# A change to a kernel

A Trainium2 kernel in raw Bass. Each change is traced through the code before it is run; then its result is given, and at the end why.

## The inputs

From the reference program:

~~~python
D_MODEL = 1024
BATCH = 1
SEQ = 512
DEPTH = 1
HEAD_DIM = 64
ATTN_HEADS = 8
ATTN_W = ATTN_HEADS * HEAD_DIM
CONV_W = 256
MEM_HEADS = 4
MEM_W = MEM_HEADS * HEAD_DIM
MIX_W = ATTN_W + CONV_W + MEM_W
N_MEM = 256
DILATED_PATTERNS = ((128, 1), (512, 4), (2048, 16))
ROPE_THETA = 500000.0
ROT_DIM = HEAD_DIM // 4
CONV_K = 31
FFN_CONV_K = 3
D_FF = 2816
IN_COLS = 3 * ATTN_W + 2 * CONV_W + MEM_W
SPLITS = (ATTN_W, 2 * ATTN_W, 3 * ATTN_W, 3 * ATTN_W + 2 * CONV_W)
NORM_EPS = 1e-6
NEG_INF = -1e30
DEPTH_2 = 2
FOX_HEADS = 8
NSA_HEADS = 8
NSA_KV_HEADS = 2
NSA_GROUP = NSA_HEADS // NSA_KV_HEADS
CMP_BLOCK = 32
CMP_STRIDE = 16
CMP_HIDDEN = 4 * HEAD_DIM
SEL_BLOCK = 64
SEL_TOPK = 16
WINDOW = 512
Q_BLOCK = 128
ROPE_DIM = HEAD_DIM // 4
D_FF_2 = 4 * D_MODEL
RMS_EPS = 1e-6
FORGET_BIAS_INIT = 3.0
FORCE_SCORE = 1e6
NEG_BIG = -1e30
FOX_W = FOX_HEADS * HEAD_DIM
NSA_W = NSA_HEADS * HEAD_DIM
KV_W = NSA_KV_HEADS * HEAD_DIM
D_IN = sum(SPLITS_2)
def setup_inputs(seed=0):
    out = dict(first_inputs(seed))
    for name, value in second_inputs(seed + 1).items():
        if name != "x":
            out[name + "_2"] = value
    return out
def setup_inputs(seed=0):
    import zlib
    import numpy as np
    out = dict(_drawn_inputs(seed))
    spreads = {}
    factors = {'mix_norm_g': 6.98,
     'mem_norm_g': 8.0,
     'q_norm_g': 8.0,
     'k_norm_g': 8.0,
     'mq_norm_g': 8.0,
     'mk_norm_g': 8.0,
     'conv_dw_b': 4.167,
     'conv_ln_g': 6.126,
     'conv_ln_b': 7.287,
     'ffn_norm_g': 3.717,
     'ffn_dw_b': 3.722,
     'norm_mix_2': 7.44,
     'b_forget_2': 5.378,
     'cmp_pos_2': 8.0,
     'cmp_b1_2': 8.0,
     'cmp_b2_2': 8.0,
     'norm_mlp_2': 3.831,
     'norm_final_2': 2.867}
    for name, (base, spread) in spreads.items():
        noise = np.random.default_rng([zlib.crc32(name.encode()), seed]).standard_normal(out[name].shape)
        drawn = base * np.exp(spread * noise) if base else spread * noise
        out[name] = __import__('jax').numpy.asarray(drawn.astype(out[name].dtype))
    for name, factor in factors.items():
        out[name] = (out[name] * factor).astype(out[name].dtype)
    return out
~~~

## The kernel

This version passes the check below. Parts that the changes do not touch are left out, as marked.

~~~python
import numpy as np
import concourse.bass as bass
from concourse import mybir
from contextlib import ExitStack
P = 128
S = 512
D = 1024
DC = D // P
HD = 64
NMEM = 256
CONV_K, CONV_W = 31, 256
HALO = CONV_K // 2
FF1, FF2 = 2816, 4096
LAYERS = 2
CMP_LEN, CMP_STEP = 32, 16
NCMP = (S - CMP_LEN) // CMP_STEP + 1
EPS = 1e-6
BIG = 1e30
TT = S // P
RING = 3
# ... lines 21 to 45 left out
def build(nc, xT, memT, positions, wstream, params, fconst, bconst, lncount, trig2, out):
# ... lines 47 to 50 left out
    with ctx:
        KIB = 1024
        base = 16512
        def at(name, shape, dtype, offset):
            return nc.alloc_sbuf_tensor_at(name, [P, *shape], dtype, offset=base + offset)
        def sem(name):
            return ctx.enter_context(nc.semaphore(name))
# ... lines 58 to 64 left out
        R = 84 * KIB
        T = R + 88 * KIB
# ... lines 67 to 69 left out
        qm = at("qm", [2, S], f32, R + 32 * KIB)
        km = at("km", [2, NMEM], f32, R + 36 * KIB)
# ... lines 72 to 84 left out
        cos1 = at("cos1", [S], f32, R + 79 * KIB)
        sin1 = at("sin1", [S], f32, R + 81 * KIB)
        mem_x = at("mem_x", [DC, NMEM], f32, R)
        mn_hi = at("mn_hi", [DC, NMEM], f32r, R + 51 * KIB)
        mn_lo = at("mn_lo", [DC, NMEM], f32r, R + 59 * KIB)
# ... lines 90 to 96 stand in the diff
        hid1_lo = at("hid1_lo", [22, S], f32r, R + 44 * KIB)
        qa = at("qa", [4, S], f32, R)
        ka = at("ka", [4, S], f32, R + 8 * KIB)
        va = at("va", [TT, 512], f32, R + 24 * KIB)
        qb = at("qb", [4, S], f32, R + 32 * KIB)
        ksw = at("ksw", [2, S], f32, R + 40 * KIB)
# ... lines 103 to 113 left out
        cprob = at("cprob", [8, 32], f32, R + 63 * KIB)
        cprobT = at("cprobT", [TT, 256], f32, R + 84 * KIB)
# ... lines 116 to 124 stand in the diff
        mx_hi, mx_lo = mx[:, :, 0, :], mx[:, :, 1, :]
        ya_hi = at("ya_hi", [4, S], f32r, R + 68 * KIB)
# ... lines 127 to 134 left out
        ri = at("ri", [S], f32, T + 6 * KIB)
        tmp = at("tmp", [3, S], f32, T + 8 * KIB)
        t1 = at("t1", [S], f32, T + 14 * KIB)
# ... lines 138 to 144 left out
        Q = T + 16 * KIB
# ... lines 146 to 151 left out
        neg_g = at("neg_g", [2], f32, Q)
# ... lines 153 to 158 left out
        ident, rot, headmean, mean1024, mean256 = (fc[:, i * P:(i + 1) * P] for i in range(5))
# ... lines 160 to 166 left out
        def pcol(name, i=0, n=1):
            a = PAR[name][0] + i
            return par[:, a:a + n]
        ps = [ctx.enter_context(nc.psum_tensor(f"bank{i}", [P, S], f32)) for i in range(8)]
        w_loaded = [sem(f"w_loaded{i}") for i in range(RING)]
        wake_set, zero_set, w_rounded, w_split, blocks_done = sem("wake_set"), sem("zero_set"), sem("w_rounded"), sem("w_split"), sem("blocks_done")
        x_loaded = [sem(f"x_loaded{n}") for n in range(4)]
        mem_loaded, par_loaded, mask_loaded, pos_loaded, lnc_loaded = (
            sem(n) for n in ("mem_loaded", "par_loaded", "mask_loaded", "pos_loaded", "lnc_loaded"))
        norm_sq, norm_sum, norm_rt, norm_hi, norm_lo = (
            sem(n) for n in ("norm_sq", "norm_sum", "norm_rt", "norm_hi", "norm_lo"))
# ... lines 178 to 191 stand in the diff
        scored, row_min, row_exp, row_sum, p_scaled, p_turned, p_kept, pv_done = (
            sem(n) for n in ("scored", "row_min", "row_exp", "row_sum", "p_scaled", "p_turned", "p_kept",
                             "pv_done"))
        conv_taps, ln_sum, ln_centred, ln_sq, ln_rt, ln_full, ln_hi, ln_lo = (
            sem(n) for n in ("conv_taps", "ln_sum", "ln_centred", "ln_sq", "ln_rt", "ln_full", "ln_hi", "ln_lo"))
        ln_ri, ln_row = sem("ln_ri"), sem("ln_row")
        o_hi, o_lo = sem("o_hi"), sem("o_lo")
# ... lines 199 to 201 left out
        fg_turned, fg_abs, fg_exp, fg_log, fg_cum, fg_parts = (
# ... lines 203 to 211 left out
        tiles, taken = [], {"act": 0, "dve": 0, "w1": 0}
# ... lines 213 to 216 left out
        def tile(kind, i, block, n, bank=None):
            who = TAKER[kind]
            taken[who] += 1
            tiles.append((kind, i, block, n, len(tiles) % 4 if bank is None else bank, who, taken[who]))
            return len(tiles) - 1
        IN1 = []
        for n, (kind, i) in enumerate(IN1_ORDER):
# ... lines 224 to 229 stand in the diff
        OUT1 = [tile("add", m, B_OUT1 + m, 1) for m in range(DC)]
        UP1 = [tile(("fg", "fu")[i % 2], i // 2, B_UP1 + i, 1) for i in range(44)]
        DN1 = [tile("add", m, B_DOWN1 + DOWN1_BLOCKS * m, DOWN1_BLOCKS) for m in range(DC)]
        HEAD2 = [("gate", 0), ("kz", 0), ("cmp", 0), ("kz", 1), ("cmp", 1), ("kz", 2), ("kz", 3)]
        TURN2 = [[("qr", i) for i in range(4)], [("kr", 0), ("kr", 1), ("v", 4), ("v", 5)],
                 [("v", i) for i in range(4)], [("cp", i) for i in range(4)]]
# ... lines 236 to 252 left out
                ph[f"down{half}"] = [tile("add", m, u + 16 + 2 * m, 2) for m in range(DC)]
            LIN.append(ph)
        def idx_of_rope(t):
            return tiles[t][1] + (4 if tiles[t][0] == "kr" else 0)
        def filled(t):
            return tiles[t][2] + tiles[t][3]
        def took(t):
            return {"act": act_took, "dve": dve_took, "w1": w1_took}[tiles[t][5]], tiles[t][6]
# ... lines 261 to 274 left out
        NORM_G = {0: "mix_g", 1: "mem_g", 2: "ffn_g", 3: "norm_mix0", 4: "norm_mlp0", 5: "norm_mix1",
# ... lines 276 to 288 left out
        def width(u):
            kind, _, t = units[u][:3]
# ... lines 291 to 302 left out
        def output(u):
            kind, h, t = units[u][:3]
            cols_ = slice(t * P, (t + 1) * P)
# ... lines 306 to 309 left out
        def group_output(u):
            _, h, t = units[u][:3]
            t2 = units[u + 2][2]
            both, row = ((ya_hi, ya_lo), h // 2) if units[u][0] == "fox" else ((yn_hi, yn_lo), h % 4)
# ... lines 314 to 330 left out
        def _(sp):
# ... lines 332 to 337 left out
            def load(slot, b, unsplit_before=False):
                if unsplit_before:
                    sp.wait_ge(blocks_done, b + (1 - RING))
                else:
                    sp.wait_ge(w_split, b + (1 - RING))
                sp.dma_start(w_raw[:, slot, :], wstream[b]).then_inc(w_loaded[slot], 16)
            for b in range(RING, SINES_AT):
                load(b % RING, b)
            sp.wait_ge(trig_packed, 1)
# ... lines 347 to 354 stand in the diff
                    load(b0 % RING, b0, unsplit_before=True)
                    b0 += 1
# ... lines 357 to 371 left out
        def _(pool):
# ... lines 373 to 394 left out
            def scale_gate(l):
                b = GATE_BLOCK[l]
                slot = b % RING
# ... lines 398 to 402 left out
                g_ = pcol(NORM_G[3 + 2 * l], 0, DC)
                nc.gpsimd.tensor_tensor(gate_weights(slot).rearrange("p (c n) -> p c n", n=32), w_, bass.AP(g_.tensor, g_.offset, [g_.ap[0], [1, DC], [0, 32]]),
                                        ALU.mult).then_inc(w_split, 1)
            for n, (b0, b1) in enumerate(RUNS):
# ... lines 407 to 412 left out
                if b1 < NBLOCKS:
                    with pool.Fori(0, 4) as turn:
                        for j in range(6):
                            slot, loads = (b1 + j) % RING, turn * 2 + ((b1 + j) // RING + 1)
# ... lines 417 to 424 left out
        def _(pe):
            last_on_bank = {}
            def linear(t, hi, lo, cols_, chunks, ready=None, first_chunk=0, last=True, base=0, part=None):
                kind, i, block_, n, bank, _, _ = tiles[t]
# ... lines 429 to 481 left out
            def linear_gate(t, n):
                _, _, block_, _, bank, _, _ = tiles[t]
# ... lines 484 to 497 left out
            def linear_w1(t, half):
                _, n, block_, _, bank, _, _ = tiles[t]
# ... lines 500 to 520 left out
            def norm_mean_half(n, part, cols_=S):
# ... lines 522 to 530 left out
                src = (sq if n != 1 else sqm)[:, last, :] if part else (acc if n != 1 else accm)[:, :]
# ... lines 532 to 548 left out
            def linear_pair(ta, tb, ready, n=None):
                for c in range(DC):
                    linear(ta, hn_hi, hn_lo, S, DC, ready, part=(c, c + 1))
                    linear(tb, hn_hi, hn_lo, S, DC, part=(c, c + 1))
                    if n is not None and c == 3:
                        norm_rows(n)
            def turn_tile(src, bank, n, rows=P):
                for t in range(n):
# ... lines 557 to 572 stand in the diff
                    _, h, t = units[u][:3]
                    w = width(u)
                    if u - u0 < 4:
                        pe.wait_ge(*freed[u - u0])
                    elif in_place(u - 4):
# ... lines 578 to 582 left out
                for u in range(i, i + n):
                    _, h, t = units[u][:3]
# ... lines 585 to 606 left out
            def values(j):
                kind, _, t = units[j][:3]
# ... lines 609 to 747 left out
            for i in range(len(IN1) + 2):
                if i < len(IN1):
                    t = IN1[i]
                    if tiles[t][0] in ("km", "vm"):
                        linear(t, mn_hi, mn_lo, NMEM, DC, (norm_lo, DC) if tiles[t][:2] == ("km", 0) else None)
# ... lines 753 to 776 left out
                if 0 <= i - 1 < len(IN1):
                    t = IN1[i - 1]
                    w = tokens(t)
                    if t in QK:
                        pe.wait_ge(qk_sq, QK[t] + 1)
                        if QK[t]:
                            pe.wait_ge(qk_ri, QK[t])
                        for c in range(w // P):
# ... lines 785 to 793 stand in the diff
                            pe.wait_ge(v_kept, TURNED[t])
                        else:
                            pe.wait_ge(norm_acc, 2 * (DC - 2))
                        turn_tile(vt1[:, TURNED[t] % 2, :], 6, w // P).then_inc(v_turned, 1)
                if 0 <= i - 2 < len(IN1) and IN1[i - 2] in QK:
                    t = IN1[i - 2]
# ... lines 800 to 811 left out
            for t in OUT1[0:2]:
                linear(t, mix_hi, mix_lo, S, DC, part=(4, DC))
# ... lines 814 to 816 left out
            for t in UP1[2:]:
# ... lines 818 to 824 stand in the diff
                on_bank = {tiles[t][4]: t for t in jobs}
# ... lines 826 to 839 stand in the diff
                        turn_tile(sq[:, v_done % 2, :], 6, TT).then_inc(v_turned, 1)
                        v_done += 1
                for i in range(len(jobs) + 2):
                    if i == 0:
                        pe.wait_ge(mask_loaded, 16)
                    if i < len(jobs) and tiles[jobs[i]][0] == "w1":
# ... lines 846 to 863 left out
                    elif i < len(jobs) - 1 and i > 2 and tiles[jobs[i - 1]][0] == "w1":
# ... lines 865 to 875 left out
                        if tiles[jobs[i - 2]][0] == "w1":
                            linear_w1(jobs[i - 2], 1)
                    if 0 <= i - 1 < len(jobs) and not (i < len(jobs) and tiles[jobs[i]][0] == "w1"):
# ... lines 879 to 888 left out
                    if i == 15:
                        pe.wait_ge(*took(ph["cmp"][1]))
                        for g in range(2):
                            for f in range(2):
                                mm = nc.tensor.matmul(ps[4][:, g * NCMP:(g + 1) * NCMP], pcol(f"w2_k{l}", f * P, P),
                                                      hidc[:, 0, f, g * NCMP:(g + 1) * NCMP], start=f == 0, stop=f == 1)
# ... lines 895 to 901 stand in the diff
                        pe.wait_ge(*took(ph["cmp"][3]))
                        pe.wait_ge(v_kept, v_done)
# ... lines 904 to 949 left out
        def _(act):
            A = nc.scalar.activation
# ... lines 952 to 1011 left out
            def exp_row(u):
                kind, w = units[u][0], width(u)
                act.wait_ge(row_min, u + 1)
                src = srow[:, u % 4, :] if kind == "b1" else s_bank(u)[:, 0:w]
                k = col_of(u)
                ins = A(exponentials(u), src, ACT.Exp, scale=-1.0, bias=cols[:, 0, k:k + 1], accum_out=cols[:, 1, k:k + 1])
                if kind not in GATED:
                    ins.then_inc(row_exp, 1)
                else:
                    ins.then_inc(row_sum, 1)
                    act.wait_ge(row_sum, sum(1 for v in units[:u + 1] if v[0] in GATED))
                    _, h, t = units[u][:3]
# ... lines 1024 to 1069 left out
            def compressed_exp(u0, t):
# ... lines 1071 to 1074 left out
                A(cprob[:, :, 0:NCMP], crow[:, 0:8 * NCMP].rearrange("p (h n) -> p h n", h=8), ACT.Exp,
                  scale=-1.0).then_inc(c_exp, 1)
# ... lines 1077 to 1082 stand in the diff
            norm_first_squares(0, x)
            act.wait_ge(mem_loaded, 16)
            norm_first(1, mem_x, mn_hi)
            norm_first_root(0)
# ... lines 1087 to 1093 stand in the diff
                        act.wait_ge(ln_centred, c + 1)
                        A(sqc[:, c, :], conv_acc[:, c, :], ACT.Square).then_inc(ln_sq, 1)
                    act.wait_ge(ln_sum, 2)
                    A(lnr[:, :], ps[3][:, 0:TT], ACT.Sqrt, bias=pcol("eps")).then_inc(ln_rt, 1)
                    exp_row(0)
                if i == len(IN1):
# ... lines 1100 to 1107 left out
                if i < len(IN1):
                    t = IN1[i]
                    kind, idx, _, _, bank = tiles[t][:5]
                    w = tokens(t)
                    if kind == "gg":
                        act.wait_ge(rs_applied, SCALED[t])
                        if idx:
                            act.wait_ge(*took(IN1[0]))
                        A(tmp[:, 2, :], ps[bank][:, :], ACT.Sigmoid).then_inc(act_took, 1)
                    elif t in QK:
                        e = QK[t]
                        act.wait_ge(blocks_done, filled(t))
# ... lines 1120 to 1136 stand in the diff
                        if TURNED[t] >= 2:
                            act.wait_ge(v_turned, TURNED[t] - 1)
                        A(vt1[:, TURNED[t] % 2, 0:w], ps[bank][:, 0:w], ACT.Copy).then_inc(act_took, 1)
                if 1 <= i:
                    t = IN1[i - 1]
                    kind, idx = tiles[t][:2]
                    w = tokens(t)
                    if t in QK:
# ... lines 1145 to 1150 stand in the diff
                        if e:
                            act.wait_ge(qk_row, e)
                        else:
                            act.wait_ge(*took(IN1[2]))
                        col = cols[:, 1, half]
                        A(tmp[:, 2, 0:w].rearrange("p (n d) -> p n d", d=HD),
                          bass.AP(col.tensor, col.offset, [col.ap[0], [1, n8], [0, HD]]), ACT.Copy).then_inc(qk_wide, 1)
                    if t in TURNED:
# ... lines 1159 to 1163 left out
                        for c in range(w // P):
                            d = v1[:, c, idx * P:(idx + 1) * P] if kind == "v" else vm[:, c, idx * P:(idx + 1) * P]
                            at_ = c if kind == "v" else TT + c
                            ins = A(d, ps[6][:, c * P:(c + 1) * P], ACT.Copy, scale=cols[:, 2, at_:at_ + 1])
# ... lines 1168 to 1175 left out
            for j in range(22 + 1):
                for k in range(2):
                    if j < 22:
# ... lines 1179 to 1183 left out
                        A(yrow[:, (2 * j + k) % 4, :], ps[tiles[t][4]][:, :], ACT.Identity, scale=pcol("ffn_w", 3 * ch + 1),
                          bias=pcol("ffn_b", ch)).then_inc(ff_lin, 1)
                    p_ = j - 1
                    if p_ >= 0 and k == 0:
                        act.wait_ge(*took(UP1[2 * p_]))
                        A(yrow[:, (2 * p_) % 4, :], yrow[:, (2 * p_) % 4, :], ACT.Silu).then_inc(ff_silu, 1)
# ... lines 1190 to 1196 stand in the diff
                act.dma_start(cs2[:, :, :], trig2).then_inc(trig2_loaded, 16)
                jobs = ph["in"]
                for i in range(len(jobs) + 1):
# ... lines 1200 to 1208 stand in the diff
                            A(ka[:, idx, :], src[:, :], ACT.Copy).then_inc(act_took, 1)
                        elif kind == "v":
                            vi = v_done + V_SEQ[idx]
                            act.wait_ge(v_turned, vi - 1)
                            A(sq[:, vi % 2, :], src[:, :], ACT.Copy).then_inc(act_took, 1)
# ... lines 1214 to 1223 stand in the diff
                            for g in range(2):
                                A(cmp_t[0:64, g, :], src[64 * g:64 * g + 64, :], ACT.Copy)
                                ins = A(cmp_t[64:128, g, 0:S - 1], src[64 * g:64 * g + 64, 1:S], ACT.Copy)
                            ins.then_inc(act_took, 1)
                    if i >= 1:
                        t = jobs[i - 1]
                        kind, idx = tiles[t][:2]
# ... lines 1231 to 1235 left out
                    if i >= 2 and tiles[jobs[i - 2]][0] == "w1" and tiles[jobs[i - 2]][1] % 2:
                        t = jobs[i - 2]
                        kv = tiles[t][1] // 2
                        act.wait_ge(blocks_done, filled(t))
                        A(w1sum[:, :], ps[7][:, kv * 256:(kv + 1) * 256], ACT.Copy).then_inc(w1_kept, 1)
                        act.wait_ge(w1_folded, 2 * l + kv + 1)
                        for f in range(2):
                            a_ = P + (2 * kv + f) * 2 * NCMP
                            A(hidc[:, kv, f, :], ps[4][:, a_:a_ + 2 * NCMP], ACT.Gelu_apprx_tanh,
                              bias=pcol(f"b1_{'kv'[kv]}{l}", f)).then_inc(w1_took, 1)
# ... lines 1246 to 1252 stand in the diff
                    act.wait_ge(mix_full, DC * l + m + 1)
                    A(mx_hi[:, m, :], tmp[:, m % 3, :], ACT.Copy, scale=0.5).then_inc(mix_rounded, 1)
                norm_ahead(4 + 2 * l, ph["out"])
                for half in range(2):
                    for i, t in enumerate(ph[f"up{half}"]):
                        n = 22 + 32 * l + 16 * half + i
                        act.wait_ge(*took(t))
# ... lines 1260 to 1271 left out
        def _(dve):
            V = nc.vector
            chain = [0]
            def link(ins):
                chain[0] += 1
                ins.then_inc(dve_chain, 1)
                dve.wait_ge(dve_chain, chain[0])
# ... lines 1279 to 1292 left out
            def scale(t):
                dve.wait_ge(blocks_done, filled(t))
                bank = ps[tiles[t][4]]
# ... lines 1296 to 1478 left out
            ang, turns, red = (angle[:, i, :] for i in range(3))
# ... lines 1480 to 1485 left out
            for c_ in (C1, C2, C3):
                link(V.scalar_tensor_tensor(out=ang, in0=turns, scalar=-c_, in1=ang, op0=ALU.mult, op1=ALU.add))
            link(V.tensor_scalar(turns, ang, np.pi / 2, None, ALU.add))
            link(V.tensor_scalar(red, turns, PI, -TWO_PI, ALU.is_gt, ALU.mult))
# ... lines 1490 to 1495 stand in the diff
            for i in range(len(IN1) + 2):
                if i == 4:
                    for c in range(1, DC - 1):
                        norm_add(1, c, NMEM)
                if i == 6:
                    dve.wait_ge(trig_ready, 128)
# ... lines 1502 to 1512 left out
                if i < len(IN1) and tiles[IN1[i]][0] == "gg":
# ... lines 1514 to 1518 left out
                    dve.wait_ge(*took(IN1[i]))
                    dve.wait_ge(rs_applied, SCALED[IN1[i]])
                    V.tensor_tensor(conv_in[:, c, HALO:HALO + S], ps[tiles[IN1[i - 1]][4]][:, :], tmp[:, 2, :],
                                    ALU.mult).then_inc(dve_took, 1)
                if 0 <= i - 1 < len(IN1) and IN1[i - 1] in QK:
# ... lines 1524 to 1538 stand in the diff
                    dve.wait_ge(qk_sum, e + 1)
                    if e >= 2:
                        dve.wait_ge(qk_wide, e - 1)
                    var, tall = ps[4][:, 16:16 + n8], ps[4][:, 32:32 + n8]
                    V.tensor_tensor(var.rearrange("p (t h) -> p t h", h=2), ps[4][:, 0:n8].rearrange("p (t h) -> p t h", h=2),
                                    bass.AP(extra.tensor, extra.offset, [extra.ap[0], [1, n8 // 2], [0, 2]]),
                                    ALU.add).then_inc(qk_var, 1)
# ... lines 1546 to 1551 left out
                    V.scalar_tensor_tensor(out=cols[:, 1, half], in0=tall, scalar=1.5, in1=cols[:, 1, half],
                                           op0=ALU.add, op1=ALU.mult).then_inc(qk_ri, 1)
                if 0 <= i - 2 < len(IN1) and IN1[i - 2] in QK:
                    t = IN1[i - 2]
                    kind, idx = tiles[t][:2]
# ... lines 1557 to 1577 stand in the diff
                V.tensor_tensor(mix_lo[:, 4 + c, :], lny[:, c, :], mix_hi[:, 4 + c, :].bitcast(f32),
                                ALU.subtract).then_inc(ln_lo, 1)
# ... lines 1580 to 1582 left out
            for j in range(22 + 1):
                for k in range(2):
# ... lines 1585 to 1592 left out
                    if p_ >= 0 and k == 1:
                        dve.wait_ge(ff_full, p_ + 1)
                        dve.wait_ge(ff_hi, p_ + 1)
                        V.tensor_tensor(hid1_lo[:, p_, :], tmp[:, p_ % 3, :], hid1_hi[:, p_, :].bitcast(f32),
                                        ALU.subtract).then_inc(ff_lo, 1)
                    if j < 22:
                        t = UP1[2 * j + k]
                        ch, y, src = j + 22 * k, yrow[:, (2 * j + k) % 4, :], ps[tiles[t][4]]
                        dve.wait_ge(ff_lin, 2 * j + k + 1)
                        link(V.scalar_tensor_tensor(out=y[:, 1:S], in0=src[:, 0:S - 1], scalar=pcol("ffn_w", 3 * ch),
                                                    in1=y[:, 1:S], op0=ALU.mult, op1=ALU.add))
# ... lines 1604 to 1646 stand in the diff
                        dve.wait_ge(cmp_out, 2 * l + 2)
                        a_ = PAR[f"b2_v{l}"][0]
                        for r in range(4):
                            ins = V.tensor_tensor(vbd[32 * r:32 * r + NCMP, :, r * HD:(r + 1) * HD],
                                                  ps[6][0:NCMP, 0:P].rearrange("p (g d) -> p g d", g=2),
                                                  par[0:NCMP, a_:a_ + P].rearrange("p (g d) -> p g d", g=2), ALU.add)
# ... lines 1653 to 1655 left out
                    if i < len(jobs) and tiles[jobs[i]][0] == "cp":
# ... lines 1657 to 1667 left out
                    if i < len(jobs) and tiles[jobs[i]][0] == "cmp":
                        kv = tiles[jobs[i]][1]
                        dve.wait_ge(*took(jobs[i]))
                        for g in range(2):
                            src = cmp_t[:, g, 0:1]
                            src = bass.AP(src.tensor, src.offset, [src.ap[0], [2, 16], [CMP_STEP, NCMP]])
# ... lines 1674 to 1676 left out
                            ins = V.tensor_tensor(d, src, pv, ALU.add)
# ... lines 1678 to 1701 left out
                    if i == 8:
# ... lines 1703 to 1705 left out
                        link(V.tensor_tensor(rt[0:8, :], cum, c3[0:8, :], ALU.subtract))
                        link(V.tensor_copy(mid_b[0:8, :], rt[0:8, :]))
                        V.tensor_copy(c3[32:40, :], mid_b[0:8, :])
# ... lines 1709 to 1715 stand in the diff
                        dve.wait_ge(cmp_rot, l + 1)
                        for g in range(2):
                            cs_ = [csc[:, n, 0:NCMP] for n in range(2)]
                            sl = slice(g * NCMP, (g + 1) * NCMP)
                            link(V.tensor_tensor(tmp[:, 0, sl], t1[:, sl], cs_[0], ALU.mult))
                            link(V.tensor_tensor(tmp[:, 1, sl], ps[5][:, sl], cs_[1], ALU.mult))
                            rows = slice(64 * g, 64 * g + 64)
                            ins = V.tensor_tensor(kc[rows, g, :], tmp[rows, 0, sl], tmp[rows, 1, sl], ALU.add)
# ... lines 1724 to 1771 left out
def _stream(i):
    w, kvm = i["w_in"][0], i["w_mem_kv"][0]
    glu = w[:, 1536:2048].reshape(D, 2, 2, P).transpose(0, 2, 1, 3).reshape(D, 512)
    at = {"ga": (glu, 0, 256), "gg": (glu, 128, 256), "q": (w, 0, P), "k": (w, 512, P), "v": (w, 1024, P),
          "qm": (w, 2048, P), "km": (kvm, 0, P), "vm": (kvm, 256, P)}
    out = []
    for kind, n in IN1_ORDER:
# ... lines 1779 to 1783 left out
    for l in range(LAYERS):
# ... lines 1785 to 1792 left out
        w1 = [a.reshape(4, 4, P, 256).transpose(0, 2, 1, 3).reshape(4, P, 1024) for a in i["cmp_w1_2"][l]]
        w1 = [w1[0][:2], w1[0][2:], w1[1][:2], w1[1][2:]]
# ... lines 1795 to 1799 left out
        out.append(np.stack([_blocks(ga), _blocks(gb)], axis=1).reshape(-1, P, 1024))
# ... lines 1801 to 1805 left out
    return np.ascontiguousarray(np.concatenate(out, axis=0))
# ... lines 1807 to 1810 left out
        at, w = PAR[name]
# ... lines 1812 to 1845 left out
def _inv_freq():
    f = np.float32
    return np.power(f(500000.0), -np.arange(0, 16, 2, dtype=f) / f(16)).astype(f)
def _constants():
    f = np.float32
    p = np.arange(P)
    rot = np.zeros((P, P), f)
# ... lines 1853 to 1859 stand in the diff
    valid0 = np.zeros((P, 32), f)
    valid0[:, :NCMP] = end[None, :] <= p[:, None]
    n = np.arange(64)
    both = ((p[:, None] % 64 == n[None, :]) & (n[None, :] < 2 * NCMP)).astype(f)
    parts = (p[:, None] % 32 == np.arange(32)[None, :]).astype(f)
# ... lines 1865 to 1872 left out
        for part in (0, 32, 64):
# ... lines 1874 to 1877 left out
    count = (gap <= 64).astype(int) + ((gap % 4 == 0) & (gap <= 256)) + ((gap % 16 == 0) & (gap <= 1024))
    lnc = np.where(count > 0, -np.log(np.maximum(count, 1)), BIG).astype(f)
    lnc = lnc.reshape(TT, P, S).transpose(1, 0, 2)
    inv = np.zeros((P, 1), f)
# ... lines 1882 to 1888 stand in the diff
    from concourse.bass_utils import run_bass_kernel_spmd
    i = {k: np.asarray(v) for k, v in inputs.items()}
    fconst, bconst, lnc, trig2 = _constants()
# ... lines 1892 to 1904 left out
~~~

## The check

Each version is built for the chip and then run in the instruction-level simulator with its race detector on. The run must end, and the outputs must be finite and agree with the reference within bounds. A version can fail by a data race, a semaphore race, a deadlock, NaN or inf, wrong values, a read of memory that it has not written, or a refusal by the build. The simulator fills memory that was never written with NaN and refuses most reads of bytes that still belong to an earlier tile. The race detector takes semaphore waits and drains, with what follows from them, as order. Queue order serves between TensorE's matmuls and transposes, except in the row-tile case below; on another engine it does not order a compute instruction's write after an earlier compute instruction's read, whatever the distance. It also counts as data races, when nothing orders them, two engines on one PSUM bank and 32-partition quadrant, reads included; two matmuls from different row tiles of one tiling mode into one bank and quadrant; and two Pool instructions in which different Q7 cores both read or both write the same 16 partitions, the cores being counted from each operand's start partition. A wait on an engine's compute instruction covers its earlier compute instructions. Most reads of SBUF or PSUM bytes last written under another tensor's name are refused, padding included.

## Change 1, to the kernel above

~~~diff
--- before.py
+++ after.py
@@ -90,7 +90,7 @@
         angle = at("angle", [3, 32], f32, R + 32 * KIB)
         pos_i = at("pos_i", [32], dt.int32, R + 33 * KIB)
         pos_f = at("pos_f", [32], f32, R + 34 * KIB)
-        trig = at("trig", [2, 32], f32, R + 35 * KIB)
+        trig = at("trig", [3, 32], f32, R + 35 * KIB)
         mix_hi = at("mix_hi", [DC, S], f32r, R)
         mix_lo = at("mix_lo", [DC, S], f32r, R + 16 * KIB)
         hid1_hi = at("hid1_hi", [22, S], f32r, R)
@@ -116,9 +116,8 @@
         cmp_t = at("cmp_t", [2, S], f32, R + 66 * KIB)
         cmp_g = at("cmp_g", [2, 16, 64], f32, R + 70 * KIB)
         w1sum = at("w1sum", [256], f32, R + 62 * KIB)
-        rope_hi = at("rope_hi", [2, S], f32r, R + 16 * KIB)
-        rope_lo = at("rope_lo", [2, S], f32r, R + 20 * KIB)
-        rot_r = at("rot_r", [P], f32r, R + 64 * KIB)
+        rope_v = at("rope_v", [2, S], f32, R + 16 * KIB)
+        rope_w = at("rope_w", [2, S], f32, R + 20 * KIB)
         cs2 = at("cs2", [2, S], f32, R + 82 * KIB)
         sg = at("sg", [2 * DC, S], f32, R)
         mx = at("mx", [DC, 2, S], f32r, R)
@@ -178,14 +177,13 @@
         par_early, fc_loaded, norm_cols = sem("par_early"), sem("fc_loaded"), sem("norm_cols")
         norm_acc, norm_ri, norm_row = sem("norm_acc"), sem("norm_ri"), sem("norm_row")
         csc_kept, trig_scaled = sem("csc_kept"), sem("trig_scaled")
-        rope_split, rot_rounded = sem("rope_split"), sem("rot_rounded")
+        rope_moved = sem("rope_moved")
         rs_kept, rs_applied, rope_in, gated = sem("rs_kept"), sem("rs_applied"), sem("rope_in"), sem("gated")
         act_took, dve_took, dve_chain, act_chain = (
             sem(n) for n in ("act_took", "dve_took", "dve_chain", "act_chain"))
-        qk_sq, qk_sum, qk_var, qk_rt, qk_ri, qk_wide, qk_row, qk_raw, qk_final, rope_sum = (
-            sem(n) for n in ("qk_sq", "qk_sum", "qk_var", "qk_rt", "qk_ri", "qk_wide", "qk_row", "qk_raw", "qk_final",
-                             "rope_sum"))
-        rotated, roped, v_turned, v_kept = sem("rotated"), sem("roped"), sem("v_turned"), sem("v_kept")
+        qk_sq, qk_sum, qk_var, qk_rt, qk_ri, qk_wide, qk_row, qk_raw, qk_final = (
+            sem(n) for n in ("qk_sq", "qk_sum", "qk_var", "qk_rt", "qk_ri", "qk_wide", "qk_row", "qk_raw", "qk_final"))
+        v_turned, v_kept = sem("v_turned"), sem("v_kept")
         trig_angle, trig_filled, trig_packed, trig_ready = (
             sem(n) for n in ("trig_angle", "trig_filled", "trig_packed", "trig_ready"))
         norm_gx, w1_took, w1_kept, w1_folded = sem("norm_gx"), sem("w1_took"), sem("w1_kept"), sem("w1_folded")
@@ -224,6 +222,8 @@
             IN1.append(tile(kind, i, B_IN1 + n, 1, n if n < 4 else (n - 4) % 3))
         QK = {t: e for e, t in enumerate(t for t in IN1 if tiles[t][0] in ("q", "k", "qm", "km"))}
         ROPE = {t: n for n, t in enumerate(t for t in IN1 if tiles[t][0] in ("q", "k"))}
+        RAW = {t: n for n, t in enumerate(t for t in IN1 if tiles[t][0] in ("qm", "km"))}
+        SWAPPED = ((0, 8), (8, 0), (64, 72), (72, 64))
         TURNED = {t: n for n, t in enumerate(t for t in IN1 if tiles[t][0] in ("v", "vm"))}
         def tokens(t):
             return NMEM if tiles[t][0] in ("km", "vm") else S
@@ -347,8 +347,9 @@
             sp.wait_ge(trig_filled, 2)
             for n, full in enumerate((sin1, cos1)):
                 for row in (0, 8, 64, 72):
+                    part = 2 if n == 0 and row in (8, 72) else n
                     sp.dma_start(full[row:row + 8, :].rearrange("f (a j) -> f a j", a=16),
-                                 trig[:, n, :]).then_inc(trig_ready, 16)
+                                 trig[:, part, :]).then_inc(trig_ready, 16)
             for n, (b0, b1) in enumerate(RUNS):
                 b0 = max(b0, SINES_AT)
                 if n:
@@ -557,16 +558,6 @@
                     mm = nc.tensor.transpose(ps[bank][:, t * rows:(t + 1) * rows], src[0:rows, t * P:(t + 1) * P],
                                              ident[0:rows, 0:rows])
                 return mm
-            def rotate(n, src, cols_=S):
-                if 0 < n <= len(ROPE):
-                    pe.wait_ge(rope_sum, n)
-                elif n:
-                    pe.wait_ge(roped, n - len(ROPE))
-                nc.tensor.matmul(ps[5][:, 0:cols_], rot, src, start=True, stop=True).then_inc(rotated, 1)
-            def rotate_split(n, slot):
-                pe.wait_ge(roped, n - len(ROPE))
-                nc.tensor.matmul(ps[5][:, :], rot_r[:, :], rope_hi[:, slot, :], start=True, stop=False)
-                nc.tensor.matmul(ps[5][:, :], rot_r[:, :], rope_lo[:, slot, :], start=False, stop=True).then_inc(rotated, 1)
             def scores(i, u0, freed, n=2):
                 kind = units[i][0]
                 for u in range(i, i + n):
@@ -785,9 +776,6 @@
                             mm = nc.tensor.matmul(ps[4][:, 2 * c:2 * c + 2], sq[:, QK[t] % 2, c * P:(c + 1) * P],
                                                   headmean[:, 0:P:HD], start=True, stop=True)
                         mm.then_inc(qk_sum, 1)
-                    if t in ROPE:
-                        pe.wait_ge(qk_raw, QK[t] + 1)
-                        rotate(ROPE[t], tmp[:, ROPE[t] % 2, :])
                     if t in TURNED:
                         pe.wait_ge(*took(t))
                         if TURNED[t]:
@@ -818,7 +806,7 @@
                 linear(t, hn_hi, hn_lo, S, DC)
             for n, t in enumerate(DN1):
                 linear(t, hid1_hi, hid1_lo, S, 22, (ff_lo, 0) if n == 0 else None)
-            roped_n, v_done = len(ROPE), len(TURNED)
+            v_done = len(TURNED)
             for l in range(LAYERS):
                 ph = LIN[l]
                 jobs = ph["in"]
@@ -826,14 +814,9 @@
                 spare = (w1_kept, 2 * l + 2)
                 first_free = [spare if b == 7 else took(on_bank[b]) for b in ((2, 7, 0, 1) if l == 0 else (0, 1, 2, 7))]
                 def finish(m):
-                    nonlocal roped_n, v_done
+                    nonlocal v_done
                     t = jobs[m]
                     kind = tiles[t][0]
-                    if kind in ("qr", "kr"):
-                        pe.wait_ge(rot_rounded, l + 1)
-                        pe.wait_ge(rope_split, 6 * l + idx_of_rope(t) + 1)
-                        rotate_split(roped_n, roped_n % 2)
-                        roped_n += 1
                     if kind == "v":
                         pe.wait_ge(*took(t))
                         pe.wait_ge(v_kept, v_done)
@@ -895,7 +878,6 @@
                         mm.then_inc(cmp_out, 1)
                     if i == 18:
                         pe.wait_ge(cmp_biased, l + 1)
-                        pe.wait_ge(roped, roped_n - len(ROPE))
                         nc.tensor.matmul(ps[5][:, 0:2 * NCMP], rot, t1[:, 0:2 * NCMP], start=True,
                                          stop=True).then_inc(cmp_rot, 1)
                     if i == 25:
@@ -1077,6 +1059,10 @@
             def compressed_keep(u0, t):
                 act.wait_ge(c_turned, TT * LIN_OF[u0] + t + 1)
                 A(cprobT[:, t, :], ps[3][:, 0:256], ACT.Copy).then_inc(c_kept, 1)
+            def move_rows(n, src):
+                act.wait_ge(rope_in, n + 1)
+                for to, at_ in SWAPPED:
+                    act.dma_start(rope_w[to:to + 8, n % 2, :], src[at_:at_ + 8, :]).then_inc(rope_moved, 16)
             norm_first(0, x, hn_hi)
             act.dma_start(pos_i[:, :], positions).then_inc(pos_loaded, 16)
             act.dma_start(par[:, EARLY:], params[:, EARLY:]).then_inc(par_loaded, 16)
@@ -1087,7 +1073,8 @@
             act.wait_ge(norm_row, 1)
             A(rs[:, :], ps[7][:, :], ACT.Copy).then_inc(rs_kept, 1)
             act.wait_ge(trig_angle, 1)
-            A(trig[:, :, :], angle[:, 0:2, :], ACT.Sin).then_inc(trig_packed, 1)
+            A(trig[:, 0:2, :], angle[:, 0:2, :], ACT.Sin)
+            A(trig[:, 2, :], angle[:, 0, :], ACT.Sin, scale=-1.0).then_inc(trig_packed, 1)
             for i in range(len(IN1) + 1):
                 if i == len(IN1) - 1:
                     for c in range(2):
@@ -1120,17 +1107,12 @@
                         if e >= 2:
                             act.wait_ge(qk_sum, e - 1)
                         A(sq[:, e % 2, 0:w], ps[bank][:, 0:w], ACT.Square).then_inc(qk_sq, 1)
-                        if t in ROPE:
-                            if ROPE[t] >= 2:
-                                act.wait_ge(rotated, ROPE[t] - 1)
-                            A(tmp[:, ROPE[t] % 2, :], ps[bank][:, :], ACT.Identity,
-                              scale=neg_g[:, 0:1] if kind == "q" else pcol("k_g")).then_inc(qk_raw, 1)
-                        elif kind == "qm":
+                        if kind == "qm":
                             A(qm[:, idx, :], ps[bank][:, :], ACT.Identity, scale=neg_g[:, 1:2]).then_inc(qk_raw, 1)
-                        else:
+                        elif kind == "km":
                             A(km[:, idx, :], ps[bank][:, 0:w], ACT.Identity, scale=pcol("mk_g")).then_inc(qk_raw, 1)
-                        if t not in ROPE:
-                            act.wait_ge(qk_raw, e + 1)
+                        if t in RAW:
+                            act.wait_ge(qk_raw, RAW[t] + 1)
                             act.sem_inc(act_took, 1)
                     elif t in TURNED:
                         act.wait_ge(blocks_done, filled(t))
@@ -1145,6 +1127,8 @@
                         e, n8 = QK[t], 2 * w // P
                         q_like = kind in ("q", "qm")
                         half = slice(8 * (e % 2), 8 * (e % 2) + n8)
+                        if t in ROPE:
+                            move_rows(ROPE[t], tmp[:, ROPE[t] % 2, :])
                         act.wait_ge(qk_var, e + 1)
                         A(cols[:, 1, half], ps[4][:, 16:16 + n8], ACT.Sqrt, scale=64.0 if q_like else 1.0).then_inc(qk_rt, 1)
                         act.wait_ge(qk_ri, e + 1)
@@ -1190,7 +1174,7 @@
                     if p_ >= 0 and k == 1:
                         act.wait_ge(ff_full, p_ + 1)
                         A(hid1_hi[:, p_, :], tmp[:, p_ % 3, :], ACT.Copy).then_inc(ff_hi, 1)
-            roped_n, v_done = 8, 6
+            v_done = 6
             for l in range(LAYERS):
                 ph = LIN[l]
                 norm_ahead(3 + 2 * l, LIN[0]["down1"] if l else DN1)
@@ -1200,9 +1184,7 @@
                     if i < len(jobs):
                         t = jobs[i]
                         kind, idx, _, _, bank = tiles[t][:5]
-                        if kind in ("qr", "kr"):
-                            act.wait_ge(blocks_done, filled(t))
-                        elif kind not in ("cp", "w1"):
+                        if kind not in ("cp", "w1", "qr", "kr"):
                             act.wait_ge(rs_applied, SCALED[t])
                         src = ps[bank]
                         if kind == "kz":
@@ -1214,10 +1196,8 @@
                         elif kind == "gate":
                             A(fgs[:, :], src[:, :], ACT.Identity, bias=pcol(f"fgate_b{l}")).then_inc(act_took, 1)
                         elif kind in ("qr", "kr"):
-                            rn = roped_n + idx + (4 if kind == "kr" else 0)
-                            act.wait_ge(roped, max(rn - 1 - len(ROPE), 0))
-                            A(rope_hi[:, rn % 2, :], src[:, :], ACT.Copy,
-                              scale=-0.125 if kind == "qr" else 1.0).then_inc(rope_in, 1)
+                            n = len(ROPE) + 6 * l + idx_of_rope(t)
+                            move_rows(n, rope_v[:, n % 2, :])
                         elif kind == "cmp":
                             if idx:
                                 act.wait_ge(cmp_full, 2 * l + 1)
@@ -1246,7 +1226,6 @@
                     if i == 3:
                         act.wait_ge(fg_abs, l + 1)
                         A(z32[:, 2, :, :], z32[:, 1, :, :], ACT.Exp, scale=-1.0).then_inc(fg_exp, 1)
-                roped_n += 6
                 v_done += 6
                 attend(FIRST["fox", l], FIRST["nsa", l], ph["gates"])
                 for m in range(DC):
@@ -1490,6 +1469,7 @@
             link(V.tensor_tensor(turns, turns, red, ALU.add))
             link(V.tensor_scalar(turns, turns, PI, -PI, ALU.min, ALU.max))
             V.tensor_scalar(ang, ang, PI, -PI, ALU.min, ALU.max).then_inc(trig_angle, 1)
+            V.memset(rope_w[:, :, :], 0.0)
             V.memset(conv_in[:, :, 0:HALO], 0.0)
             V.memset(conv_in[:, :, HALO + S:], 0.0)
             dve.wait_ge(rs_kept, 1)
@@ -1524,15 +1504,13 @@
                     t = IN1[i - 1]
                     kind, idx, _, _, bank = tiles[t][:5]
                     if t in ROPE:
-                        n = ROPE[t]
-                        part = (t1, ri)[n % 2]
-                        dve.wait_ge(rotated, n + 1)
-                        V.scalar_tensor_tensor(out=part[:, :], in0=ps[bank][:, :],
-                                               scalar=neg_g[:, 0:1] if kind == "q" else pcol("k_g"), in1=cos1[:, :],
-                                               op0=ALU.mult, op1=ALU.mult).then_inc(dve_took, 1)
-                        link(V.tensor_tensor(ps[5][:, :], ps[5][:, :], sin1[:, :], ALU.mult))
-                        dve.wait_ge(*took(t))
-                        V.tensor_tensor(part[:, :], ps[5][:, :], part[:, :], ALU.add).then_inc(rope_sum, 1)
+                        g_ = neg_g[:, 0:1] if kind == "q" else pcol("k_g")
+                        dve.wait_ge(blocks_done, filled(t))
+                        V.scalar_tensor_tensor(out=tmp[:, ROPE[t] % 2, :], in0=ps[bank][:, :], scalar=g_, in1=sin1[:, :],
+                                               op0=ALU.mult, op1=ALU.mult).then_inc(rope_in, 1)
+                        dve.wait_ge(qk_sq, QK[t] + 1)
+                        link(V.scalar_tensor_tensor(out=ps[bank][:, :], in0=ps[bank][:, :], scalar=g_, in1=cos1[:, :],
+                                                    op0=ALU.mult, op1=ALU.mult))
                     e, n8 = QK[t], 2 * tokens(t) // P
                     half = slice(8 * (e % 2), 8 * (e % 2) + n8)
                     extra = cols[:, 3, TT:TT + 2] if kind == "km" else cols[:, 3, 0:TT]
@@ -1557,21 +1535,24 @@
                     e, w = QK[t], tokens(t)
                     dve.wait_ge(qk_row, e + 1)
                     if t in ROPE:
-                        n = ROPE[t]
-                        part = (t1, ri)[n % 2]
-                        dve.wait_ge(rope_sum, n + 1)
+                        part = (t1, ri)[ROPE[t] % 2]
+                        dve.wait_ge(*took(t))
                         if kind == "q":
                             V.tensor_tensor(q1[:, idx, :], ps[7][:, :], part[:, :], ALU.mult).then_inc(qk_final, 1)
                         else:
                             V.tensor_tensor(k1[:, idx, :], ps[7][:, :], part[:, :], ALU.mult).then_inc(qk_final, 1)
                     elif kind == "qm":
-                        dve.wait_ge(qk_raw, e + 1)
+                        dve.wait_ge(qk_raw, RAW[t] + 1)
                         V.tensor_tensor(qm[:, idx, :], ps[7][:, :], qm[:, idx, :], ALU.mult).then_inc(qk_final, 1)
                     else:
-                        dve.wait_ge(qk_raw, e + 1)
+                        dve.wait_ge(qk_raw, RAW[t] + 1)
                         V.tensor_tensor(km[:, idx, :], ps[7][:, 0:w], km[:, idx, :], ALU.mult).then_inc(qk_final, 1)
                 for _ in range(IN1_TAPS.get(i, 0)):
                     conv_tap()
+                if 0 <= i - 1 < len(IN1) and IN1[i - 1] in ROPE:
+                    n, bank = ROPE[IN1[i - 1]], tiles[IN1[i - 1]][4]
+                    dve.wait_ge(rope_moved, 64 * (n + 1))
+                    V.tensor_tensor((t1, ri)[n % 2][:, :], ps[bank][:, :], rope_w[:, n % 2, :], ALU.add).then_inc(dve_took, 1)
             attend_first(len(U1))
             for c in range(2):
                 dve.wait_ge(ln_hi, c + 1)
@@ -1604,43 +1585,37 @@
                         V.scalar_tensor_tensor(out=y[:, 0:S - 1], in0=src[:, 1:S], scalar=pcol("ffn_w", 3 * ch + 2),
                                                in1=y[:, 0:S - 1], op0=ALU.mult, op1=ALU.add).then_inc(dve_took, 1)
             add_residual(DN1, 3)
-            roped_n = len(ROPE)
             for l in range(LAYERS):
                 ph = LIN[l]
                 dve.wait_ge(blocks_done, B_L + l * LAYER_BLOCKS)
                 V.memset(kc[:, :, :], 0.0)
                 V.memset(vbd[:, :, :], 0.0)
                 V.memset(cmp_g[:, :, :, 2 * NCMP:], 0.0)
-                V.tensor_copy(rot_r[:, :], rot).then_inc(rot_rounded, 1)
+                V.memset(rope_w[:, :, :], 0.0)
                 link(V.memset(c3[:, :], 0.0))
                 norm_factor(3 + 2 * l)
                 jobs = ph["in"]
                 dve.wait_ge(rs_kept, 3 + 2 * l)
                 for i in range(len(jobs) + 2):
-                    if 0 <= i - 2 < len(jobs) and tiles[jobs[i - 2]][0] in ("qr", "kr"):
-                        t = jobs[i - 2]
-                        kind, idx, _, _, bank = tiles[t][:5]
-                        dve.wait_ge(fg_parts, l + 1)
+                    if i < len(jobs) and tiles[jobs[i]][0] in ("qr", "kr"):
+                        kind, _, _, _, bank = tiles[jobs[i]][:5]
+                        n = len(ROPE) + 6 * l + idx_of_rope(jobs[i])
                         dve.wait_ge(trig_scaled, 2 * (l + 1))
-                        dve.wait_ge(roped, roped_n - len(ROPE))
-                        dve.wait_ge(rotated, roped_n + 1)
-                        V.scalar_tensor_tensor(out=t1[:, :], in0=ps[bank][:, :], scalar=-0.125 if kind == "qr" else 1.0,
-                                               in1=cs2[:, 0, :], op0=ALU.mult, op1=ALU.mult).then_inc(dve_took, 1)
-                        link(V.tensor_tensor(ps[5][:, :], ps[5][:, :], cs2[:, 1, :], ALU.mult))
-                        dve.wait_ge(*took(t))
-                        if kind == "qr":
-                            V.tensor_tensor(qb[:, idx, :], ps[5][:, :], t1[:, :], ALU.add).then_inc(roped, 1)
-                        else:
-                            V.tensor_tensor(ksw[:, idx, :], ps[5][:, :], t1[:, :], ALU.add).then_inc(roped, 1)
-                        roped_n += 1
-                    if i < len(jobs) and tiles[jobs[i]][0] in ("qr", "kr"):
-                        kind, idx, _, _, bank = tiles[jobs[i]][:5]
-                        n = 6 * l + idx_of_rope(jobs[i])
-                        dve.wait_ge(rope_in, n + 1)
-                        V.scalar_tensor_tensor(out=rope_lo[:, n % 2, :], in0=ps[bank][:, :],
-                                               scalar=-0.125 if kind == "qr" else 1.0,
-                                               in1=rope_hi[:, n % 2, :].bitcast(f32), op0=ALU.mult,
-                                               op1=ALU.subtract).then_inc(rope_split, 1)
+                        dve.wait_ge(blocks_done, filled(jobs[i]))
+                        for m, out_ in ((1, rope_v[:, n % 2, :]), (0, ps[bank][:, :])):
+                            ins = V.scalar_tensor_tensor(out=out_, in0=ps[bank][:, :],
+                                                         scalar=-0.125 if kind == "qr" else 1.0, in1=cs2[:, m, :],
+                                                         op0=ALU.mult, op1=ALU.mult)
+                            if m:
+                                ins.then_inc(rope_in, 1)
+                            else:
+                                link(ins)
+                    if 0 <= i - 1 < len(jobs) and tiles[jobs[i - 1]][0] in ("qr", "kr"):
+                        kind, idx, _, _, bank = tiles[jobs[i - 1]][:5]
+                        n = len(ROPE) + 6 * l + idx_of_rope(jobs[i - 1])
+                        dve.wait_ge(rope_moved, 64 * (n + 1))
+                        V.tensor_tensor((qb if kind == "qr" else ksw)[:, idx, :], ps[bank][:, :], rope_w[:, n % 2, :],
+                                        ALU.add).then_inc(dve_took, 1)
                     if i < len(jobs) and jobs[i] in SCALED:
                         scale(jobs[i])
                     if i == 26:
@@ -1709,7 +1684,6 @@
                         link(V.tensor_tensor(t1[0:8, :], rt[0:8, :], mid_b[0:8, :], ALU.subtract))
                         V.tensor_copy(c3[64:72, :], t1[0:8, :]).then_inc(fg_parts, 1)
                     if i == 17:
-                        dve.wait_ge(roped, roped_n - len(ROPE))
                         dve.wait_ge(cmp_out, 2 * l + 1)
                         V.tensor_scalar(t1[:, 0:62], ps[4][:, 0:62], pcol(f"b2_k{l}"), None, ALU.add).then_inc(cmp_biased, 1)
                     if i == 19:
@@ -1853,7 +1827,7 @@
     for h in (0, 64):
         for d in range(8):
             rot[h + d + 8, h + d] = -1.0
-            rot[h + d, h + d + 8] = 1.0
+            rot[h + d, h + d + 8] = -1.0
     headmean = (p[:, None] // HD == p[None, :] // HD).astype(f) / HD
     tri = (np.arange(S)[None, :] >= p[:, None]).astype(f)
     end = np.arange(NCMP) * CMP_STEP + CMP_LEN - 1
@@ -1882,7 +1856,8 @@
     for h in (0, 64):
         inv[h:h + 8, 0] = inv[h + 8:h + 16, 0] = _inv_freq()
     ang = (i[None, :].astype(f) * inv).astype(f)
-    trig2 = np.stack([np.cos(ang), np.sin(ang)], axis=1).astype(f)
+    sign = np.where(p % 64 // 8 == 1, f(-1), f(1))
+    trig2 = np.stack([np.cos(ang), sign[:, None] * np.sin(ang)], axis=1).astype(f)
     return fconst, bconst, np.ascontiguousarray(lnc), np.ascontiguousarray(trig2)
 def kernel(**inputs):
     import concourse.bacc as bacc
~~~

### Trace

1. The diff, hunk by hunk.
 - `trig` grows to [3, 32] at R+35K, 384 bytes.
 - `rope_hi`, `rope_lo` and `rot_r` go; `rope_v` (R+16K) and `rope_w` (R+20K), [2, S] f32, come.
 - Semaphore `rope_moved` replaces `rope_split`, `rot_rounded`, `rope_sum`, `rotated` and `roped`.
 - `RAW` and `SWAPPED` are new.
 - SP fills `sin1` rows 8 and 72 from `trig[:, 2]`.
 - PE loses `rotate`, `rotate_split` and their waits on `qk_raw` and `roped`.
 - ACT gains `move_rows` (four DMAs into `rope_w`) and a negated Sin; it loses the raw copy to `tmp`.
 - DVE gains memsets of `rope_w`, two products per q/k tile (one in place in PSUM) and an add, in both phases.
 - `rot` changes sign in columns 8–15 of each head and `trig2` on rows 8–15.

2. Signs. Formerly `rot[h+d+8, h+d] = -1` gave out[d] = -src[d+8], and out[d+8] = +src[d], then times sin. Now w[0:8] = v[8:16] with sine negated there, so -src·sin; w[8:16] = v[0:8], so +src·sin. Rows 64 and 72 match. Rows outside `SWAPPED` stay at the memset's 0. The compressed keys still use `rot`: its -1 meets a sine negated on rows 8–15, giving plus, provided `csc` comes from `trig2`; those lines are left out. The values agree.

3. `trig` ends at R+35K+384, below `km` at R+36K. ACT writes all three parts before or with `trig_packed`, and a wait on the second Sin covers the first. SP waits for `trig_packed` before its later fills. No unwritten part is read.

4. Does `rope_w` collide with a first-phase tensor? The printed `mix_lo` and `hid1_hi` cover R+20K..24K; what else lies there in the first phase depends on lines 67–69 and 72–84, which are left out. In the second phase the memset follows `dve.wait_ge(blocks_done, B_L + l * LAYER_BLOCKS)`, so PE's earlier reads there are done. Nothing is settled against the first phase.

5. `rope_w` slots. DMA n goes to slot n%2 after `act.wait_ge(rope_in, n + 1)`. The add that read the slot for n-2 precedes that increment in DVE order, and a wait on an instruction covers earlier ones. `tmp` and `rope_v` slot n are rewritten only after DVE has waited for `rope_moved` of n-2. Memset and DMA are ordered by the same `rope_in`. These close.

6. Counters. `rope_moved` gains 4×16 = 64 per tile, and `64 * (n + 1)` fits: n = 0 gives 64, n = 7 gives 512, layer 0's first gives 576. `RAW` counts only qm and km tiles, matching the remaining `qk_raw` increments. `dve_took` still rises once per q/k tile, at the add. The counts agree.

7. First-phase pair on one bank. In DVE trip i, for t = IN1[i-1]:
 `dve.wait_ge(blocks_done, filled(t))`, then product one: reads `ps[bank]`, writes `tmp[:, ROPE[t] % 2, :]`, `.then_inc(rope_in, 1)`.
 `dve.wait_ge(qk_sq, QK[t] + 1)`, then product two: `out=ps[bank][:, :], in0=ps[bank][:, :]`.
 Is product two's write ordered after product one's read? The only wait between them is on `qk_sq`, incremented by ACT's `Square`. That Square waits for `blocks_done`, not for `rope_in`. Product one's completion is signalled on `rope_in`, which DVE never waits for. `link` follows product two, so its wait comes too late. Reading and writing inside product two is harmless, but product one is another instruction. The check states that queue order off TensorE does not order a write after an earlier read. With ROPE n = 0, slot 0, both cover all 128 partitions × 512 columns of the same bank, with no edge between read and write. The middle tile n = 4 and the last n = 7 have the same form.

8. Could an indirect chain close it? `qk_sq` at e+1 for this tile needs ACT's Square of this tile, which ACT issues before `move_rows` for the same tile, the only waiter on this `rope_in` value. So `qk_sq` cannot carry product one's completion. The read and the write remain unordered: likely a data race on every first-phase q/k tile.

9. Same bank, ACT against DVE. Product one and Square both read `ps[bank]` after `blocks_done`. The Trainium skill's PSUM page says two engines on one bank and quadrant collide, reads included. If IN1[i-2] is in `QK`, DVE's Newton step of the previous trip must follow ACT's Sqrt, queued after this Square, so that case is likely covered through a wait in lines 1546–1551. After a `v` or `gg` tile no printed wait covers it. `IN1_ORDER` is left out, so this stays possible, adding to step 7.

10. Second phase. The loop `for m, out_ in ((1, rope_v[...]), (0, ps[bank][:, :]))` issues a read of `ps[bank]` with `rope_in`, then immediately a write of `ps[bank]`; not even a foreign wait stands between. This is the same unordered write after read, for n = 8 through 19.

11. `rope_moved` in the second phase. In trip i DVE increments `rope_in` for job i before it waits for `64 * (n + 1)` of job i-1. With two adjacent rope jobs, ACT may have DMAs for n and n+1 in flight on one semaphore. The Trainium skill's DMA page warns that a shared semaphore then fills from the later DMA's early increments; with 8 partitions on HWDGE, 16-8 = 8 arrive at once. In the first phase, DVE waits at the end of the same trip, so no overlap there. The job order lines are left out, but `TURN2` lists four `qr` in a row. This is a later semaphore hazard.

12. Weighing. The first fault met is step 7's in-place PSUM write by DVE after its own unfenced read, present on the first q/k tile whatever the schedule. Steps 9 and 11 are possible further faults, the last one later in the run. The arithmetic itself is sound, so wrong values are not the leading expectation. The forecast is a data race in PSUM in the first phase.

Verdict before the run: it fails with a data race (chance of passing: 6 in 100).

### Result

The version failed with a data race.

~~~text
PsumBankConflict: PSUM bank conflict (core 0): DVE READ(bank1) and the earlier Activation READ(bank1) both use PSUM bank 1, partitions 0-31, and nothing orders them: the earlier instruction is Activation instruction #70 and engine DVE is only synchronized with Activation instructions through #67.
Prior Instruction I-12677 : ACT Activation wait:S[qk_sum]>=1 out=[dt.float32@sq_120_set:[[1024, 128], [1, 512]]] in=[dt.float32@bank1_set:[[512, 128], [1, 512]], 0, 1, 0] func=ActivationFunctionType.Square  update:S[qk_sq]++1
Current Instruction I-15398 : DVE TensorScalarPtr wait:S[blocks_done]>=9 out=[dt.float32@tmp_123_set:[[1536, 128], [1, 512]]] in=[dt.float32@bank1_set:[[512, 128], [1, 512]], dt.float32@neg_g_134_set:[[2, 128], [1, 1]], dt.float32@sin1_75_set:[[512, 128], [1, 512]]] op0=AluOpType.mult reverse0=False op1=AluOpType.mult reverse1=False apply_transpose=False is_tensor_scalar_addr=False is_scalar_tensor_tensor=True is_tensor_tensor_scan=False negate_second_output=False  update:S[rope_in]++1
~~~

## Trying a fix

Step 9 found this: DVE's `rope_in` product reads `bank1` after only `blocks_done` >= 9, unordered against Activation #70's Square (synchronized through #67). The repair moves the `qk_sq` wait ahead. It also closes steps 7 and 10 with a `rope_in` wait, and step 11 by adding before the next product.

~~~diff
--- before.py
+++ after.py
@@ -1507,7 +1507,8 @@
                         g_ = neg_g[:, 0:1] if kind == "q" else pcol("k_g")
                         dve.wait_ge(blocks_done, filled(t))
+                        dve.wait_ge(qk_sq, QK[t] + 1)
                         V.scalar_tensor_tensor(out=tmp[:, ROPE[t] % 2, :], in0=ps[bank][:, :], scalar=g_, in1=sin1[:, :],
                                                op0=ALU.mult, op1=ALU.mult).then_inc(rope_in, 1)
-                        dve.wait_ge(qk_sq, QK[t] + 1)
+                        dve.wait_ge(rope_in, ROPE[t] + 1)
                         link(V.scalar_tensor_tensor(out=ps[bank][:, :], in0=ps[bank][:, :], scalar=g_, in1=cos1[:, :],
                                                     op0=ALU.mult, op1=ALU.mult))
@@ -1598,4 +1599,10 @@
                 dve.wait_ge(rs_kept, 3 + 2 * l)
                 for i in range(len(jobs) + 2):
+                    if 0 <= i - 1 < len(jobs) and tiles[jobs[i - 1]][0] in ("qr", "kr"):
+                        kind, idx, _, _, bank = tiles[jobs[i - 1]][:5]
+                        n = len(ROPE) + 6 * l + idx_of_rope(jobs[i - 1])
+                        dve.wait_ge(rope_moved, 64 * (n + 1))
+                        V.tensor_tensor((qb if kind == "qr" else ksw)[:, idx, :], ps[bank][:, :], rope_w[:, n % 2, :],
+                                        ALU.add).then_inc(dve_took, 1)
                     if i < len(jobs) and tiles[jobs[i]][0] in ("qr", "kr"):
                         kind, _, _, _, bank = tiles[jobs[i]][:5]
@@ -1609,12 +1616,7 @@
                             if m:
                                 ins.then_inc(rope_in, 1)
+                                dve.wait_ge(rope_in, n + 1)
                             else:
                                 link(ins)
-                    if 0 <= i - 1 < len(jobs) and tiles[jobs[i - 1]][0] in ("qr", "kr"):
-                        kind, idx, _, _, bank = tiles[jobs[i - 1]][:5]
-                        n = len(ROPE) + 6 * l + idx_of_rope(jobs[i - 1])
-                        dve.wait_ge(rope_moved, 64 * (n + 1))
-                        V.tensor_tensor((qb if kind == "qr" else ksw)[:, idx, :], ps[bank][:, :], rope_w[:, n % 2, :],
-                                        ALU.add).then_inc(dve_took, 1)
                     if i < len(jobs) and jobs[i] in SCALED:
                         scale(jobs[i])
~~~

Square now ends before either DVE product touches the bank, and the first product ends before the in-place write. In the second phase the `rope_moved` wait precedes the next `rope_in`, so no later DMA increment can overlap it. No count changes, and Square needs nothing from its own product, so no cycle arises there. The remaining risk is an order through left-out lines that the removed `roped` or `rotated` waits carried. Chance of passing: 66 in 100.

The patched version passed the check.

The run confirms that the three changes together pass; the patched version was not run on a chip. The moved `qk_sq` wait cures the reported conflict and gives up the overlap of product and Square. Neither the `rope_in` waits nor the second-phase reordering is shown by a run to be needed: they add order, and the latter gives up the next product's overlap with the previous tile's DMAs. The kept `blocks_done` wait is redundant.

## Why change 1 failed

The check's rule decides: two engines on one PSUM bank and quadrant need an order, reads included. Before the change DVE waited for `rotated`, which PE signalled after `qk_raw`, and ACT incremented that after its Square. A chip is harmed when the reads overlap: the Trainium skill's PSUM page measures ScalarE-read with VectorE-read raising `PSUM_COLLISION`, with mostly wrong data. No chip run is given.

The trace in hindsight. The forecast of a data race in PSUM in the first phase was right, but the leading cause was not the one reported; step 9 held it, only as "possible", because it rested on the left-out `IN1_ORDER`.
Step 12's "first fault met is step 7's" is false: the message names ACT's read against DVE's read, and no in-place write.
The "data race on every first-phase q/k tile" of steps 7 and 8, and step 10's second-phase form of it, are borne out by no run. The patched version puts a `rope_in` wait at both places, so its pass does not show that either was a failure of this check.
Step 11's shared `rope_moved` plays no part in the message. The patched version reorders those lines too, and that fault alone was not run. The reasoning holds where two rope jobs are adjacent: increments of the later tile's DMAs are then ordered neither after the wait nor after the increments that it counts, so they can fill the count early.

To carry over. When a change lets a second engine read a PSUM bank directly instead of through another engine's result, check that some wait, direct or through other engines, puts one read after the other wherever they share a quadrant of that bank; both waiting on the same matmul signal gives no order between them.
